# A change to a kernel

A Trainium2 kernel in raw Bass. Each change is traced through the code before it is run; then its result is given, and at the end why.

## The inputs

From the reference program:

~~~python
D_MODEL = 2048
BATCH = 1
SEQ = 512
DEPTH = 1
MEM_LEN = 256
EPS = 1e-6
HG_HEADS = 6
HG_DK = 128
HG_DV = 128
HG_WIDTH = HG_HEADS * HG_DK
HG_CHUNK = 64
DIL_GROUPS = ((128, 1), (512, 4), (2048, 16))
DIL_HEADS_PER_GROUP = 4
DIL_HEADS = DIL_HEADS_PER_GROUP * len(DIL_GROUPS)
DIL_HEAD_DIM = 64
DIL_WIDTH = DIL_HEADS * DIL_HEAD_DIM
DIL_QBLOCK = 128
ALIBI_MAX = 8.0
MEM_HEADS = 4
MEM_HEAD_DIM = 128
MEM_WIDTH = MEM_HEADS * MEM_HEAD_DIM
N_BRANCH = 3
MIX_WIDTH = HG_WIDTH + DIL_WIDTH + MEM_WIDTH
N_IN = 5 * HG_WIDTH + 3 * DIL_WIDTH + MEM_WIDTH + N_BRANCH * D_MODEL
PEER_HEADS = 8
PEER_NKEYS = 128
PEER_N_EXPERTS = PEER_NKEYS * PEER_NKEYS
PEER_HALF = 128
PEER_QDIM = 2 * PEER_HALF
PEER_TOPK = 16
PEER_TBLOCK = 64
kernel_name = "hybrid_hgrn2_dilated_mem_peer_encoder"
_drawn_inputs = setup_inputs
def setup_inputs(seed: int = 0) -> dict:
    key = jax.random.key(seed)
    ks = jax.random.split(key, 20)
    f32 = jnp.float32
    def nrm(k, shape, scale):
        return jax.random.normal(k, shape, f32) * scale
    D = D_MODEL
    return {
        "x": nrm(ks[0], (BATCH, SEQ, D), 1.0),
        "mem": nrm(ks[1], (BATCH, MEM_LEN, D), 1.0),
        "g_mix": 1.0 + nrm(ks[2], (DEPTH, D), 0.02),
        "w_in": nrm(ks[3], (DEPTH, D, N_IN), D ** -0.5),
        "b_gate": nrm(ks[4], (DEPTH, N_BRANCH * D), 0.02),
        "lb_fwd_logits": nrm(ks[5], (DEPTH + 1, HG_WIDTH), 0.1),
        "lb_bwd_logits": nrm(ks[6], (DEPTH + 1, HG_WIDTH), 0.1),
        "g_hgrn": 1.0 + nrm(ks[7], (DEPTH, HG_DV), 0.02),
        "w_mem_kv": nrm(ks[8], (DEPTH, D, 2 * MEM_WIDTH), D ** -0.5),
        "g_mem": 1.0 + nrm(ks[9], (DEPTH, D), 0.02),
        "w_up": nrm(ks[10], (DEPTH, MIX_WIDTH, D), MIX_WIDTH ** -0.5),
        "w_out": nrm(ks[11], (DEPTH, D, D), D ** -0.5),
        "g_ffn": 1.0 + nrm(ks[12], (DEPTH, D), 0.02),
        "w_peer_q": nrm(ks[13], (DEPTH, D, PEER_HEADS * PEER_QDIM), D ** -0.5),
        "peer_sub_keys": nrm(ks[14], (DEPTH, 2, PEER_NKEYS, PEER_HALF), PEER_HALF ** -0.5),
        "peer_u": nrm(ks[15], (DEPTH, PEER_N_EXPERTS, D), D ** -0.5),
        "peer_v": nrm(ks[16], (DEPTH, PEER_N_EXPERTS, D), 0.5),
        "g_final": 1.0 + nrm(ks[17], (D,), 0.02),
    }
def setup_inputs(seed=0):
    import zlib
    import numpy as np
    out = dict(_drawn_inputs(seed))
    spreads = {}
    factors = {'b_gate': 5.08, 'g_hgrn': 14.327, 'g_mem': 7.655, 'g_final': 7.988, 'g_ffn': 3.147}
    for name, (base, spread) in spreads.items():
        noise = np.random.default_rng([zlib.crc32(name.encode()), seed]).standard_normal(out[name].shape)
        drawn = base * np.exp(spread * noise) if base else spread * noise
        out[name] = __import__('jax').numpy.asarray(drawn.astype(out[name].dtype))
    for name, factor in factors.items():
        out[name] = (out[name] * factor).astype(out[name].dtype)
    return out
~~~

## The kernel

This version passes the check below. Parts that the changes do not touch are left out, as marked.

~~~python
from contextlib import ExitStack
import concourse.bass as bass
from concourse import mybir
ALU = mybir.AluOpType
ACT = mybir.ActivationFunctionType
F32 = mybir.dt.float32
F32R = mybir.dt.float32r
U32 = mybir.dt.uint32
I32 = mybir.dt.int32
AX_X = mybir.AxisListType.X
P = 128
D = 2048
KT = D // P
T = 512
TT = T // P
# ... lines 16 to 18 left out
HG = 6
DIL_G = 3
DIL_S = 2
MH = 4
PH = 8
TOPK = 16
NK = 128
LEVELS = [64, 32, 16, 8, 4, 2, 1]
HT = 8
HW = HT * P
DMW = T + 3 * P
# ... lines 30 to 39 left out
N_GATE = 3 * KT
# ... lines 41 to 51 left out
TD = T - P
TG = TD // P
# ... lines 54 to 58 left out
PAIRS_FROM = U_1 + U_2 + 2
PAIRS = (NK - PAIRS_FROM) // 2
SEVEN = ["11", "s2", "12", "s3", "s1", "22", "s4"]
TH = T // 2
assert PAIRS % 4 == 0 and 2 * PAIRS_FROM % 4 == 0
# ... lines 64 to 66 left out
C_ID, C_ONE, C_DM = 0, P, 2 * P
# ... lines 68 to 79 left out
    def __init__(self, sem, names, base=0):
        self.sem, self.names, self.n = sem, list(names), len(names)
# ... lines 82 to 88 left out
    def at(self, name, it=0):
        return it * self.n + (self.base + self.where[name])
    def wait(self, eng, name, it=0):
# ... lines 92 to 103 left out
def mem_names():
# ... lines 105 to 113 left out
    dve += steps(("mx", "nm"), 0) + steps(("mx", "nm"), 1) + steps(("rc", "sp"), 0)
    for k, (h, tt) in enumerate(u):
        dve += steps(("rc", "sp"), k + 1) + [f"ev{h}{tt}"] + ([f"ov{h - 1}"] if h and tt == 0 else [])
# ... lines 117 to 130 left out
SCATTERS = [(tt, TOPK * h + k) for h in range(PH) for tt in range(TG) for k in range(TOPK)]
# ... lines 132 to 134 left out
def dil_names():
# ... lines 136 to 138 left out
    def weights(q):
        return [f"{s}{q}" for s in ("zs", "z", "rz", "w")] + [f"sp{q}{g}" for g in range(3)]
# ... lines 141 to 176 left out
def encoder_block_kernel(nc, x_t, mem_t, const, level_mask, params, sub_keys_t,
                         w_kv, w_in, w_up, w_out, w_pq, w_u, w_v, out_t):
    ctx = ExitStack()
    with ctx:
        def sb(name, shape, dt=F32):
            return ctx.enter_context(nc.sbuf_tensor(name, shape, dt))
        def sem(name):
            return ctx.enter_context(nc.semaphore(name))
# ... lines 185 to 188 left out
        res_dram = dram("residual_scratch", [KT, P, T])
        act_dram = dram("gelu_scratch", [NK, P, T])
        gates_dram = dram("gate_matrix_scratch", [NK, P, TD])
# ... lines 192 to 195 left out
        xhi = sb("x_hi", [P, KT, T], F32R)
        xlo = sb("x_lo", [P, KT, T], F32R)
# ... lines 198 to 215 left out
        psum = ctx.enter_context(nc.psum_tensor("banks", [P, 8, T], F32))
        bank = [psum[:, b] for b in range(8)]
        y_sparse = psum[:, 4:8].rearrange("p a b -> p (a b)")
# ... lines 219 to 246 left out
        sub_keys_in = sem("sub_keys_in")
        acc2_free = sem("acc2_free")
        score_done = sem("score_done")
        score_saved = sem("score_saved")
        gate_exp = sem("gate_exp")
        gate_soft = sem("gate_soft")
        zeros_made = sem("zeros_made")
# ... lines 254 to 260 stand in the diff
        hid_hi = sem("hid_hi")
        hid_lo = sem("hid_lo")
        y_added = sem("y_added")
        result_out = sem("result_out")
        v_moved = [sem(f"v_moved{b}") for b in range(4)]
        sparse_index = sem("sparse_index")
        act_in = [sem(f"act_in{b}") for b in range(P // HID_BLOCK)]
# ... lines 268 to 276 left out
        pair_lo = sem("pair_lo")
        pair_done = sem("pair_product_done")
# ... lines 279 to 339 left out
        mhi = xlo[:, :, 0:MEM]
        mlo = xlo[:, :, MEM:2 * MEM]
# ... lines 342 to 394 left out
        sel = a(3, TT, P)
# ... lines 396 to 398 left out
        tab = cst[:, C_DM:C_DM + 3 * DMW]
        i16 = tab[:, 0:128].bitcast(U32).rearrange("p (a b c) -> p a b c", a=TT, b=2)
        i16f = tab[:, 128:256].rearrange("p (a b c) -> p a b c", a=TT, b=2)
        best = tab[:, 256:320].rearrange("p (a b) -> p a b", a=TT)
        pos = tab[:, 320:384].bitcast(U32).rearrange("p (a b) -> p a b", a=TT)
        phi = tab[:, 384:448].bitcast(U32).rearrange("p (a b) -> p a b", a=TT)
        plo = tab[:, 448:512].bitcast(U32).rearrange("p (a b) -> p a b", a=TT)
        phif = tab[:, 512:576].rearrange("p (a b) -> p a b", a=TT)
        plof = tab[:, 576:640].rearrange("p (a b) -> p a b", a=TT)
        bsum = tab[:, 768:800]
        brcp = tab[:, 800:832]
        skt = tab[:, 1024:1024 + 2 * NK].rearrange("p (a b) -> p a b", a=2)
# ... lines 411 to 414 left out
        for n in ("t2", "t1", "t4"):
            operand_t[n] = [nc.alloc_sbuf_tensor_at(f"{n}_{part}", [P, HT, TH], F32R,
                                                    offset=arena_at + 4 * (a.at + k * HT * TH))
                            for k, part in enumerate(("hi", "lo"))]
            summed_t[n] = [a(HT, TH) for _ in range(2)]
        z75 = carve(a.at + TG * T, 2, TH)
        sums = {n: v.rearrange("p a b -> p (a b)").rearrange("p (k e) -> p k e", e=P) for n, v in
                (("s2", early_a[:]), ("s3", early_b[:, 0:2]), ("s1", early_b[:, 4:6]))}
        sums["s4"] = sums["s2"]
# ... lines 424 to 435 stand in the diff
        per_token = [tab[:, 4 * TD + P * k:4 * TD + P * k + P] for k in range(5)]
        v_index, act_index = (per_token[k].bitcast(U32) for k in range(2))
        gate_sparse, act_sparse, hid_sparse = per_token[2:5]
        gate_index = tab[:, 4 * TD + 5 * P:4 * TD + (5 + TG) * P].bitcast(U32).rearrange("p (a b) -> p a b", a=TG)
        gate_place = sw.rearrange("p a b c -> p (a b c)")[:, 0:TG * P].rearrange("p (a b) -> p a b", a=TG)
        mxs = small[:, 0:8]
        rms = [small[:, 24 + TT * r:24 + TT * r + TT] for r in range(4)]
        one_over_d, epsilon = small[:, 74:75], small[:, 75:76]
        dsl = small[:, 8:14]
        dmx, dnm, ddd, ded, dsum = ([small[:, 80 + 32 * u + 4 * k:83 + 32 * u + 4 * k] for u in range(2)]
                                    for k in range(5))
        dzs, dw = (small[:, 16 + 4 * k:19 + 4 * k] for k in range(2))
        dmm, dz, drz = (small[:, 44 + k:45 + k] for k in range(3))
        hpar = small[:, 56:60]
        hdec = small[:, 60:68].rearrange("p (d t) -> p d t", d=2)
# ... lines 451 to 456 stand in the diff
        def operand_number(i, u, name):
            return 28 * i + (7 * u + SEVEN.index(name) + 1)
        def operand_slot(u, name):
            return (7 * u + SEVEN.index(name)) % 4
        def operand_source(name):
            return raw[raw_of[name]][:] if name in raw_of else sums[name]
        dil_tiles = mix_dram[0:HG].rearrange("(g s) p t -> s p g t", s=2)
        block = ctx.enter_context(nc.Block())
        @block.sync
        def _(sp):
            def stream(w, first):
                skip = 4 if first == 0 else 0
                for s in range(skip):
                    sp.dma_start(raw[s][:], w[s]).then_inc(w_loaded[s], 16)
                with sp.Fori(skip // 4, w.shape[0] // 4) as i:
                    for s in range(4):
                        sp.wait_ge(w_lo_made, 4 * i + (first + s - 3))
                        sp.dma_start(raw[s][:], w[4 * i + s]).then_inc(w_loaded[s], 16)
            zeros = early_b[:].rearrange("p a b -> p (a b)").rearrange("p (j t) -> p j t", j=HT)
            row_pieces = v_rows.rearrange("(jb jl i) (kt d) -> jb kt i jl d", jl=HT, i=P, d=P)
            def stream_and_move(w, first, pieces):
                for n in range(w.shape[0]):
                    s = n % 4
                    sp.wait_ge(w_lo_made, first + n - 3)
                    sp.dma_start(raw[s][:], w[n]).then_inc(w_loaded[s], 16)
                    if w is w_in and n in range(24, 40):
                        sp.wait_ge(zeros_made, 1)
                        sp.dma_start(gates_dram[HT * (n - 24):HT * (n - 23)].rearrange("j p t -> p j t"), zeros)\
                            .then_inc(gates_zeroed, 16)
                    if n < len(pieces):
                        q = pieces[n]
                        if q >= 4:
                            sp.wait_ge(v_moved[q % 4], 16 * (q // 4))
                        sp.dma_start(row_pieces[q // KT, q % KT], w_v[q]).then_inc(v_moved[q % 4], 16)
            def load_pair(i):
                def load(name, half):
                    sp.dma_start(raw[raw_of[name]][:], w_u[4 * i + (2 * PAIRS_FROM + half)])\
                        .then_inc(w_loaded[raw_of[name]], 16)
                if isinstance(i, int) and i == 0:
                    for s, name in enumerate(("11", "12", "21", "22")):
                        sp.wait_ge(w_lo_made, 2 * (C_U + PAIRS_FROM) + s - 3)
                        load(name, s)
                else:
                    sp.wait_ge(pair_sum, 4 * i + 3)
                    load("11", 0)
                    load("21", 2)
                    sp.wait_ge(pair_sum, 4 * i + 4)
                    load("12", 1)
                    sp.wait_ge(pair_lo, 7 * i + 6)
                    load("22", 3)
# ... lines 507 to 519 stand in the diff
                        sp.dma_start(raw[s][:], w[4 * i + s]).then_inc(w_loaded[s], 16)
            m = p = 0
            for w in (w_kv, w_in, w_up, w_out, w_pq):
                if any(w is x for x in (w_in, w_up, w_out)):
                    count = min(w.shape[0], 2 * NK - p)
                    stream_and_move(w, m, range(p, p + count))
                    p += count
                else:
# ... lines 528 to 532 left out
            with sp.Fori(1, PAIRS) as i:
# ... lines 534 to 536 left out
        def _(pool):
            def low_halves(first, end):
                with pool.Fori(first // 4, end // 4) as i:
                    for s in range(4):
                        pool.wait_ge(w_hi_made, 4 * i + (s + 1))
                        nc.gpsimd.tensor_tensor(wlo[s][:], raw[s][:], whi[s][:], ALU.subtract).then_inc(w_lo_made, 1)
            def odd_tiles(r, src, his, lows):
                for k in range(1, KT, 2):
                    norm[r][0].wait(pool, f"hi{k}")
                    odd_low[r].done(nc.gpsimd.tensor_tensor(lows[:, k], src[:, k], his[:, k], ALU.subtract), f"lo{k}")
# ... lines 547 to 550 left out
            odd_tiles(2, y, xhi, xlo)
            low_halves(2 * C_PQ + 4, 2 * (C_U + PAIRS_FROM))
            gate_values = gates_dram.rearrange("j i (t o) -> (j i t) o", o=1)
            def add_gate(tt, e):
# ... lines 555 to 557 left out
                if e % TOPK == 0 and e:
                    pool.wait_ge(gates_added[tt], 16 * e)
                nc.gpsimd.indirect_dma_start(gate_values, bass.IndirectOffsetOnAxis(gate_index[:, tt, e:e + 1], 0),
                                             sel[:, 2, tt, e:e + 1], None, compute_op=ALU.add)\
                    .then_inc(gates_added[tt], 16)
# ... lines 563 to 583 left out
            for q in range(2 * NK):
                m = 2 * C_V + 4 + q
                if m < HALVES:
                    pool.wait_ge(w_hi_made, m + 1)
                    nc.gpsimd.tensor_tensor(wlo[m % 4][:], raw[m % 4][:], whi[m % 4][:], ALU.subtract)\
# ... lines 589 to 592 left out
        def _(act):
            A = nc.scalar
            def round_half(q, s, first=False):
# ... lines 596 to 598 left out
                A.activation(whi[s][:], raw[s][:], ACT.Copy).then_inc(w_hi_made, 1)
            def ahead(n, i, per, part):
                m = 2 * n + 4 + part
# ... lines 602 to 633 left out
            def norm_hi(r, src, k, out):
                norm[r][1].wait(act, f"xn{k}")
                norm[r][0].done(A.activation(out, src, ACT.Copy), f"hi{k}")
# ... lines 637 to 653 left out
            for c in range(N_KV):
# ... lines 655 to 658 left out
                A.activation(kvm[:, c], acc[c % 2][:, 0:MEM], ACT.Copy).then_inc(acc_free, 1)
# ... lines 660 to 665 left out
                if c >= 4:
                    for k in range(4 * c - 16, 4 * c - 12):
                        norm_hi(1, src_x[:, k], k, xhi[:, k])
            norm[1][1].wait(act, f"lo{KT - 1}")
            with act.Fori(0, N_MQ // 2) as i:
                for u in range(2):
                    ahead(C_MQ + u, i, 2, 0)
                    chunk_ready(C_MQ + u, i, 2)
                    A.activation(qm[:, 2 * i + u], acc[u][:], ACT.Copy).then_inc(acc_free, 1)
                    ahead(C_MQ + u, i, 2, 1)
            def gate_chunk_out(n, i, per, b, waited):
                act.wait_ge(gate_out[b], waited + 16)
                A.activation(gst[:, b], acc[n % 2][:], ACT.Copy).then_inc(acc_free, 1)
# ... lines 679 to 702 left out
            for i in range(DIL_S):
# ... lines 704 to 712 left out
                for c in range(N_DIL):
# ... lines 714 to 720 left out
                    A.activation(in_order(qkv[:, c // 3, c % 3]), by_class(acc[n % 2]), ACT.Copy,
# ... lines 722 to 725 left out
                for q in range(len(TRIPLES)):
                    for g in range(1, 3):
                        dp.wait(act, f"pt{q}2", i)
                        da.done(A.activation(ptd[:, q % 2, TT - 1 + g], dil_turned(g), ACT.Copy), f"ev{q}{g}")
# ... lines 730 to 749 left out
            def hg_head(p, v, last=False):
# ... lines 751 to 753 left out
                for c in range(N_HGC - 1):
# ... lines 755 to 758 left out
                    if c == 0:
                        hd.wait_iterations(act, i)
                        A.activation(hq, a_[:], ACT.Copy).then_inc(acc_free, 1)
                    elif c == 1:
                        A.activation(hv, a_[:], ACT.Copy).then_inc(acc_free, 1)
# ... lines 764 to 770 left out
                for x in range(2 * N_HG_GATES + 2):
                    n = first + N_HGC - 1 + x // 2
                    final = last and x == 2 * N_HG_GATES + 1
# ... lines 774 to 776 left out
                    if x == 1:
                        chunk_ready(n, p, per)
                        A.activation(hgt, acc[n % 2][:], ACT.Copy)
# ... lines 780 to 803 left out
                    if x == 12:
                        hp.wait(act, "o", i)
                        hd.wait(act, "sb0", i)
                        if last:
# ... lines 808 to 821 left out
                if not last:
# ... lines 823 to 826 left out
            def mix_high(k):
# ... lines 828 to 831 left out
                A.activation(xhi[:, k], mix_tile(k), ACT.Copy).then_inc(mix_hi, 1)
# ... lines 833 to 844 left out
            def merge_tile(u, i, last):
                if not last:
# ... lines 847 to 853 left out
                if not last:
# ... lines 855 to 862 left out
            for k in range(KT):
# ... lines 864 to 866 left out
                A.activation(xhi[:, k], merged[:, k], ACT.Copy).then_inc(merged_hi, 1)
                if k == 1:
                    ahead(C_UP + 1, E2, 2, 1)
            def out_tile(u, i, last):
                if not last:
# ... lines 872 to 877 left out
                act.dma_start(res_dram[2 * i + u], y[:, 2 * i + u]).then_inc(residual_out, 16)
# ... lines 879 to 887 left out
            for k in range(KT):
                norm_hi(2, y[:, k], k, xhi[:, k])
            norm[2][1].wait(act, f"lo{KT - 2}")
            odd_low[2].wait(act, f"lo{KT - 1}")
            def save_scores(u, i):
                act.wait_ge(score_done, 2 * i + (u + 1))
                A.activation(scores[:, :, 2 * i + u], bank[2 + u][:].rearrange("p (a b) -> p a b", a=TT), ACT.Copy)\
                    .then_inc(score_saved, 1)
            def query_chunk(u, i):
                chunk_ready(C_PQ + u, i, 2)
                A.activation(qpt[:, u], acc[u][:], ACT.Copy).then_inc(acc2_free, 1)
# ... lines 899 to 933 left out
            A.activation(sel[:, 2], sel[:, 2], ACT.Exp).then_inc(gate_exp, 1)
            expert_chunks(U_1, U_2)
            def operand_hi(i, u, name):
# ... lines 937 to 941 left out
                if isinstance(n, int) and n <= 4:
                    act.wait_ge(half_done, 2 * (C_U + PAIRS_FROM) + n - 4)
                else:
                    act.wait_ge(pair_done, n - 4)
                A.activation(whi[operand_slot(u, name)][:], operand_source(name), ACT.Copy).then_inc(pair_hi, 1)
# ... lines 947 to 956 left out
            def quarter_sums_hi():
                for k, n in enumerate(("t1", "t2", "t4")):
                    act.wait_ge(t_step, T_READY[k])
                    A.activation(operand_t[n][0][:], summed_t[n][1], ACT.Copy).then_inc(t_hi, 1)
            def third_sum_hi():
                act.wait_ge(half_done, 2 * (C_U + PAIRS_FROM) - 1)
                for k in range(2):
                    A.activation(xhi[:, 4 * k:4 * k + 4, TH:T], t3_parts[k], ACT.Copy).then_inc(t_hi, 1)
            quarter_sums_hi()
            last_chunk_ahead(PAIRS_FROM - 2, ("11", "s2"))
            last_chunk_ahead(PAIRS_FROM - 1, ("12", "s3"), third_sum_hi)
            def load_gates(s, r):
                act.dma_start(gsb[:, r], gates_dram[bass.ds(8 * s + 4 * r, 4)].rearrange("j p t -> p j t"))\
                    .then_inc(gates_read[r], 16)
            def load_gelu(s, k):
# ... lines 972 to 978 stand in the diff
                    load_gelu((k + 4) // 8, (k + 4) % 8)
            def value_hi(s):
# ... lines 981 to 989 stand in the diff
                def result(j):
                    act.wait_ge(pair_out, 16 * i + (4 * (u + 1) + j))
# ... lines 992 to 1017 stand in the diff
                        act.wait_ge(hid_product, k + 1)
                        load_gelu(0, k + 4)
# ... lines 1020 to 1039 stand in the diff
                gelu(eg.rearrange("p a b -> p (a b)")[:, TH:3 * TH], eg.rearrange("p a b -> p (a b)")[:, TH:3 * TH])
# ... lines 1041 to 1053 stand in the diff
            for r in range(2):
                load_gates(1, r)
            for b in range(2):
                act.wait_ge(gelu_out[b], 16 * (NK // 2) + 16)
            def sub_block(s, par, prepare, more):
                for x in range(KT):
                    if prepare and x in PREPARED_AT:
                        k = PREPARED_AT.index(x)
                        hidden(s + 1, k, 1 - par)
                        if k < 4:
                            load_gelu(s + 1, k + 4)
                        elif more:
                            load_gelu(s + 2, k - 4)
                        if more and k % 4 == 3:
                            load_gates(s + 2, k // 4)
                    m = 2 * C_V + KT * par + x + 4
                    if isinstance(s, int) and s == 15:
                        if x == 0:
                            act.wait_ge(rows_added, P)
                            for c in range(4):
                                A.activation(saved[:, T * c:T * c + T], bank[4 + c], ACT.Copy).then_inc(sparse_saved, 1)
# ... lines 1075 to 1077 left out
                        square_tile(3, yv, x, T)
                    elif isinstance(s, int):
# ... lines 1080 to 1090 left out
            for k in range(0, KT, 2):
                norm[3][1].wait(act, f"xn{k + 1}")
                act.dma_start(out_t[k:k + 2].rearrange("k p t -> p k t"), yv[:, k:k + 2]).then_inc(result_out, 16)
            act.wait_ge(result_out, 16 * (KT // 2))
        @block.vector
        def _(dve):
# ... lines 1097 to 1103 left out
            dve.sem_inc(pair_lo, 7)
# ... lines 1105 to 1132 left out
            for d in range(2):
                for l in range(2):
                    link(V.tensor_tensor(sh[:, d, l], lgt[:, d, l], mx[:, d], ALU.subtract))
            def norm_rest(r, src, width, gcol, his=None, lows=None):
# ... lines 1137 to 1142 left out
                def lo(k):
                    na_.wait(dve, f"hi{k}")
                    nd_.done(V.tensor_tensor(lows[:, k], src[:, k], his[:, k], ALU.subtract), f"lo{k}")
# ... lines 1146 to 1169 left out
            norm_rest(1, src_x, T, P_MIX, xhi, xlo)
# ... lines 1171 to 1189 left out
            def mem_weights(k):
                if k < len(units):
# ... lines 1192 to 1195 left out
                    md.done(V.tensor_scalar(pm[:, u], pm[:, u], mxs[:, 6 + u:7 + u], None, ALU.mult), f"sp{n}")
# ... lines 1197 to 1227 left out
            table_step(V.tensor_scalar(apart, place, small[:, 78:79], None, ALU.subtract))
# ... lines 1229 to 1237 left out
            for s in range(4):
                same = slice(32 * s, 32 * s + 32)
                table_step(V.tensor_copy(wide[same, same], apart[same, same]))
            for i in range(DIL_S):
# ... lines 1242 to 1249 left out
                def maxima(q):
# ... lines 1251 to 1265 left out
                    dd.done(V.tensor_scalar(ddd[u], dmx[u], dmm, None, ALU.subtract), f"dd{q}")
                def weights(q):
# ... lines 1268 to 1277 left out
                    for g in range(3):
                        lo, hi = (P * v for v in key_tiles(g, TRIPLES[q][0]))
                        dd.done(V.tensor_scalar(pd[:, u, g, lo:hi], pd[:, u, g, lo:hi], dw[:, g:g + 1], None,
                                                ALU.mult), f"sp{q}{g}")
# ... lines 1282 to 1310 left out
            def hg_head(pair, v, last=False):
                i = 2 * pair + v
                hd.done(V.tensor_copy(hpar, lbt[:, i]), "par")
                for d in range(2):
                    dve.wait_ge(acc_free, pair * (2 * N_H) + (C_H + N_H * v + 2 + d + 3))
# ... lines 1316 to 1331 left out
                def level_diff(l):
                    L = LEVELS[l]
                    for d in range(2):
# ... lines 1335 to 1339 left out
                        hd.done(V.tensor_tensor(o, b, ref.unsqueeze(3).broadcast_to([P, TT, P // (2 * L), 2 * L]),
                                                ALU.subtract), f"t{l}{d}")
# ... lines 1342 to 1349 left out
                for l in range(7):
# ... lines 1351 to 1356 left out
                    def half(ap, odd):
                        return ap.rearrange("p (m c) -> p m c", c=2 * L)[:, :, L * odd:L * odd + L]
                    b = l % 2
                    hd.done(V.tensor_tensor(half(hql[:, b], 1), half(hq, 1), half(he[:, 0], 1), ALU.mult), f"qo{l}")
                    hd.done(V.tensor_tensor(half(hql[:, b], 0), half(hq, 0), half(he[:, 1], 0), ALU.mult), f"qe{l}")
                    hd.done(V.tensor_tensor(half(hkl[:, b], 0), half(hk[:, 0], 0), half(he[:, 0], 0), ALU.mult), f"ke{l}")
                    hd.done(V.tensor_tensor(half(hkl[:, b], 1), half(hk[:, 1], 1), half(he[:, 1], 1), ALU.mult), f"ko{l}")
                    if l:
                        keep_level(l - 1)
                for d in range(2):
                    ha.wait(dve, "eo6", i)
                    hd.done(V.tensor_tensor(ht[:, d].rearrange("p (a b) -> p a b", a=TT),
                                            hb[:, d, :, 1 - d:P + 1 - d],
                                            hb[:, d, :, P:P + 1].broadcast_to([P, TT, P]), ALU.subtract), f"ts{d}")
# ... lines 1371 to 1396 left out
                if last:
# ... lines 1398 to 1400 left out
                if last:
# ... lines 1402 to 1412 left out
            def mix_low(k):
                dve.wait_ge(mix_hi, k + 1)
                V.tensor_tensor(xlo[:, k], mix_tile(k), xhi[:, k], ALU.subtract).then_inc(mix_lo, 1)
            with dve.Fori(0, HG // 2 - 1) as pair:
                for v in range(2):
                    hg_head(pair, v)
# ... lines 1419 to 1424 left out
            def merged_low(k):
                dve.wait_ge(merged_hi, k + 1)
                V.tensor_tensor(xlo[:, k], merged[:, k], xhi[:, k], ALU.subtract).then_inc(merged_lo, 1)
            def merge_tile(u, i, last=False):
                j = 2 * i + u
                between = merged_low if last else (lambda k: None)
# ... lines 1431 to 1436 left out
                if last:
                    V.memset(nrm, 0.0).then_inc(summed[2], 1)
                dve.wait_ge(half_done, 4 * i + (2 * C_UP + 2 * u + 2))
                between(0)
                between(1)
                up.done(V.tensor_tensor(umul[:, 0], gt[:, u, 0], bk[0][:], ALU.mult), "m2")
                between(2)
                up.done(V.tensor_tensor(umul[:, 1], gt[:, u, 2], bk[2][:], ALU.mult), "m3")
                between(3)
                up.wait(dve, "m2", j)
                up.done(V.tensor_tensor(merged[:, 2 * i + u], merged[:, 2 * i + u], umul[:, 0], ALU.add), "a1")
                between(4)
# ... lines 1449 to 1457 left out
            def residual_tile(u, i, last=False):
# ... lines 1459 to 1462 left out
                if not last:
# ... lines 1464 to 1473 left out
            norm_rest(2, y, T, P_FFN, xhi, xlo)
            with dve.Fori(0, PH) as i:
# ... lines 1476 to 1513 left out
                tk.done(V.tensor_tensor(sel[:, 2, :, bass.ds(TOPK * i, TOPK)], best,
                                        best[:, :, 0:1].broadcast_to([P, TT, TOPK]), ALU.subtract), "sub")
# ... lines 1516 to 1521 left out
                for p, f in ((0, phif), (1, plof)):
# ... lines 1523 to 1530 left out
                    tk.done(V.reduce_sum(sel[:, p, :, bass.ds(TOPK * i, TOPK)], eq2, AX_X), f"out{p}")
            dve.wait_ge(gate_exp, 1)
            e = sel[:, 2].rearrange("p a (h k) -> p (a h) k", k=TOPK)
# ... lines 1534 to 1543 left out
            for t in range(TG):
                index_step(3 + t, V.tensor_scalar(small[:, 68 + t:69 + t], small[:, 79:80], float(P * t), None, ALU.add))
            index_step(6, V.scalar_tensor_tensor(gate_place, sel[:, 1, 0:TG], float(P), sel[:, 0, 0:TG],
                                                 ALU.mult, ALU.add))
            for t in range(TG):
                index_step(7 + t, V.tensor_scalar(gate_place[:, t], gate_place[:, t], float(TD), small[:, 68 + t:69 + t],
                                                  ALU.mult, ALU.add))
            index_step(10, V.tensor_copy(gate_index, gate_place))
            index_step(11, V.tensor_scalar(small[:, 78:79], small[:, 79:80], float(TD), None, ALU.add))
            index_step(12, V.scalar_tensor_tensor(hid_sparse, sel[:, 1, TT - 1], float(P), sel[:, 0, TT - 1],
# ... lines 1554 to 1557 left out
            index_step(16, V.tensor_copy(gate_sparse, sel[:, 2, TT - 1]))
# ... lines 1559 to 1563 left out
            def quarter(v, a_, b):
                return v[:, HT * a_:HT * a_ + HT, TH * b:TH * b + TH]
            (h11, h12, h21, h22), (l11, l12, l21, l22) = ([quarter(v, a_, b) for a_ in range(2) for b in range(2)]
                                                          for v in (xhi, xlo))
            other = summed_t["t4"][0]
            quarter_step(V.tensor_tensor(other, l22, l12, ALU.subtract))
            for k, part in enumerate(t3_parts):
                four = slice(4 * k, 4 * k + 4)
                quarter_step(V.tensor_tensor(part, h22[:, four], h12[:, four], ALU.subtract))
                quarter_step(V.tensor_tensor(part, part, other[:, four], ALU.add))
            t1, t2, t4 = (summed_t[n][1] for n in ("t1", "t2", "t4"))
            quarter_step(V.tensor_tensor(other, l12, l11, ALU.subtract))
            quarter_step(V.tensor_tensor(t1, h12, h11, ALU.subtract))
            quarter_step(V.tensor_tensor(t1, t1, other, ALU.add))
            assert step[0] == T_READY[0]
            quarter_step(V.tensor_tensor(t2, h22, t1, ALU.subtract))
            quarter_step(V.tensor_tensor(t2, t2, l22, ALU.add))
            assert step[0] == T_READY[1]
            quarter_step(V.tensor_tensor(t4, h21, t2, ALU.subtract))
            quarter_step(V.tensor_tensor(t4, t4, l21, ALU.add))
            assert step[0] == T_READY[2]
            for k, n in enumerate(("t1", "t2", "t4")):
                dve.wait_ge(t_hi, k + 1)
                V.tensor_tensor(operand_t[n][1][:], summed_t[n][1], operand_t[n][0][:], ALU.subtract).then_inc(t_lo, 1)
            def third_sum_low():
                for k in range(2):
                    dve.wait_ge(t_hi, 4 + k)
                    V.tensor_tensor(xlo[:, 4 * k:4 * k + 4, TH:T], t3_parts[k], xhi[:, 4 * k:4 * k + 4, TH:T],
                                    ALU.subtract).then_inc(t_lo, 1)
# ... lines 1593 to 1595 left out
            def weight_sum(i, u, k):
# ... lines 1597 to 1600 left out
                if k == 2:
                    weights_in(i, u, "11")
                    dve.wait_ge(pair_sum, 16 * i + (4 * (u + 1) + 1))
                    ins = V.tensor_tensor(sums["s2"], sums["s1"], a11, ALU.subtract)
                if k == 3:
                    ins = V.tensor_tensor(sums["s3"], a11, a21, ALU.subtract)
                if k == 4:
                    weights_in(i, u, "12")
                    ins = V.tensor_tensor(sums["s4"], a12, sums["s2"], ALU.subtract)
                ins.then_inc(pair_sum, 1)
            def operand_lo(i, u, name):
                dve.wait_ge(pair_hi, operand_number(i, u, name))
                s = operand_slot(u, name)
                V.tensor_tensor(wlo[s][:], operand_source(name), whi[s][:], ALU.subtract).then_inc(pair_lo, 1)
            weight_sum(0, 0, 1)
            weight_sum(0, 0, 2)
            operand_lo(0, 0, "11")
            weight_sum(0, 0, 3)
            operand_lo(0, 0, "s2")
# ... lines 1620 to 1626 stand in the diff
                    dve.wait_ge(pair_out, 16 * i + (4 * (u + 1) + j))
                def stored(b):
                    dve.wait_ge(gelu_out[b], 64 * i + 16 * (PAIRS_FROM // 2 + u) + 16)
                def add(out, x, banks):
                    V.tensor_tensor(out, x, banks, ALU.add).then_inc(pair_out, 1)
                def both(b):
                    return bank[b][:].rearrange("p (z t) -> p z t", z=2)
                following = (i + 1, 0) if u == 3 else (i, u + 1)
                operand_lo(i, u, "s1")
                weight_sum(i, u, 4)
                operand_lo(i, u, "22")
                done(3)
                dve.wait_ge(pair_copied, 4 * i + (u + 2))
                dve.wait_ge(pair_gelu, 12 * i + (3 * u + 1))
                add(z6_c11, first_product.unsqueeze(1).broadcast_to([P, 2, TH]), both(5))
# ... lines 1642 to 1648 stand in the diff
                    weight_sum(*following, 2)
                done(5)
                result(1)
                add(z75, z6_c11[:, 0:1].broadcast_to([P, 2, TH]), both(6))
# ... lines 1653 to 1666 stand in the diff
                if not last:
                    operand_lo(*following, "s3")
            def product(s, k):
                dve.wait_ge(gates_read[k // 4], 16 * s + 16)
# ... lines 1671 to 1695 stand in the diff
                    block = slice(e, e + HID_BLOCK)
                    dve.wait_ge(act_in[e // HID_BLOCK], 16 * HID_BLOCK)
                    V.tensor_tensor(hid_sparse[:, block], act_sparse[:, block], gate_sparse[:, block], ALU.mult)\
                        .then_inc(sparse_index, 1)
                    dve.wait_ge(sparse_index, N_INDEX + 1 + e // HID_BLOCK)
                if e == 0:
                    V.tensor_scalar(y_sparse, rows[:, 0], hid_sparse[:, 0:1], None, ALU.mult).then_inc(rows_added, 1)
                else:
                    dve.wait_ge(rows_added, e)
                    V.scalar_tensor_tensor(y_sparse, rows[:, e % ROW_BUFS], hid_sparse[:, e:e + 1], y_sparse,
                                           ALU.mult, ALU.add).then_inc(rows_added, 1)
# ... lines 1707 to 1714 stand in the diff
                    if s:
                        dve.wait_ge(y_added, q + 1 - KT)
                    if s == 15 and x == 0:
                        dve.wait_ge(sparse_turned, 1)
                        for k in range(KT):
                            ins = V.tensor_tensor(yv[:, k, TD:T], yv[:, k, TD:T],
                                                  y_sparse[:, P * k:P * k + P], ALU.add)
                        ins.then_inc(sparse_saved, 1)
                        dve.wait_ge(sparse_saved, 5)
                    V.tensor_tensor(yv[:, x, 0:TD], yv[:, x, 0:TD], bank[x % 4][:, 0:TD], ALU.add).then_inc(y_added, 1)
                    if s < 15 and x - 1 in PREPARED_AT:
                        low_part(s + 1, PREPARED_AT.index(x - 1), (s + 1) % 2)
# ... lines 1727 to 1730 left out
            norm_rest(3, yv, T, P_FIN)
        @block.tensor
        def _(pe):
# ... lines 1734 to 1736 left out
            def half(m, s, out, tiles, k0, first, last, his=xhi, los=xlo, ready=None, width=T):
                pe.wait_ge(w_lo_made, m + 1)
                for k in tiles:
# ... lines 1740 to 1742 left out
                    f, e = first and k == tiles[0], last and k == tiles[-1]
# ... lines 1744 to 1747 left out
            def chunk_half(n, i, per, x, width=T, halves=1, **operands):
                s = (2 * n + x) % 4
                ins = half(i * (2 * per) + (2 * n + x), s, acc[n % 2][:, 0:width], list(range(8)), 8 * x, x == 0,
# ... lines 1751 to 1760 left out
            def mean_of_squares(r, width, sums):
                last = square_slot(r, KT - 1, width)
                pe.wait_ge(summed[r], sums)
                pe.wait_ge(squared[r], KT)
                for tt in range(width // P):
                    for s, part in enumerate((nrm, last)):
                        ins = M.matmul(norm_bank(r)[:, tt:tt + 1], part[:, P * tt:P * tt + P], one_over_d,
# ... lines 1768 to 1825 left out
            for k, (h, tt) in enumerate(units):
# ... lines 1827 to 1832 left out
                md.wait(pe, f"sp{h}{tt}")
# ... lines 1834 to 1843 left out
            for i in range(DIL_S):
                first = C_D + i * N_D
                def scores_of(q):
                    tt, a_ = TRIPLES[q]
                    r = slice(64 * a_, 64 * a_ + 64)
# ... lines 1849 to 1875 left out
                for q, (tt, a_) in enumerate(TRIPLES):
# ... lines 1877 to 1881 left out
                    for g in range(3):
                        dd.wait(pe, f"sp{q}{g}", i)
# ... lines 1884 to 1909 left out
            def hg_head(p, v):
# ... lines 1911 to 1922 left out
                for x in range(2 * N_HG_GATES + 2):
# ... lines 1924 to 1955 left out
                    if x == 12:
                        hd.wait(pe, "sb0", i)
                        for tt in range(TT):
                            o = bank[6][:, P * tt:P * tt + P]
                            cols = slice(P * tt, P * tt + P)
# ... lines 1961 to 1973 left out
            def merge_half(u, i, x, halves=1, ready=None):
                bk = [b[:] for b in bank[3 * u:3 * u + 3]]
                m = 4 * i + (2 * C_UP + 2 * u + x)
                if x == 0:
                    up.wait(pe, "m3", 2 * i + (u - 2))
                    half(m, 2 * u, bk[1], range(HG), 0, True, True, ready=ready)
                    ins = half(m, 2 * u, bk[2], range(HG, HT), 0, True, False, ready=ready)
                else:
                    half(m, 2 * u + 1, bk[2], range(2), HT, False, True, ready=ready)
                    ins = half(m, 2 * u + 1, bk[0], range(2, HT), HT, True, True, ready=ready)
# ... lines 1984 to 2000 left out
            def scores_of(u, i):
                pe.wait_ge(acc2_free, 2 * i + (u + 3))
                if u or not isinstance(i, int):
# ... lines 2004 to 2034 left out
            def product_of(i, u, name, out, k0, b0, his=xhi, los=xlo):
                pe.wait_ge(pair_lo, operand_number(i, u + 1, name))
                s = operand_slot(u, name)
                cols = slice(b0, b0 + TH)
# ... lines 2039 to 2043 left out
                ins.then_inc(pair_done, 1)
            def pair(i, u):
                def result(j):
                    pe.wait_ge(pair_out, 16 * i + (4 * u + j))
                pe.wait_ge(pair_copied, 4 * i + (u + 1))
                product_of(i, u, "11", bank[4][:, 0:TH], 0, 0)
                pe.wait_ge(t_lo, 2)
                result(1)
                product_of(i, u, "s2", bank[5][:, 0:TH], 0, 0, *operand_t["t2"])
                product_of(i, u, "12", bank[5][:, TH:T], HT, 0)
                pe.wait_ge(t_lo, 5)
                result(3)
                product_of(i, u, "s3", bank[6][:, 0:TH], 0, TH)
                product_of(i, u, "s1", bank[6][:, TH:T], 0, 0, *operand_t["t1"])
                result(4)
                product_of(i, u, "22", bank[7][:, 0:TH], 0, 0, *operand_t["t4"])
                product_of(i, u, "s4", bank[7][:, TH:T], HT, TH)
            with pe_loop(0, PAIRS // 4 - 1) as i:
                for u in range(4):
                    pair(i, u)
            for u in range(4):
                pair(PAIRS // 4 - 1, u)
            pe.sem_inc(half_done, 4 * PAIRS)
            pe.wait_ge(acc2_free, 2 * PH + PAIRS_FROM + 2)
            def sub_block_products(s, par):
                first = isinstance(s, int) and s == 0
                for x in range(KT):
# ... lines 2071 to 2074 left out
                    if isinstance(s, int) and s == 15 and x == 2:
# ... lines 2076 to 2080 left out
                    half(m, (2 * C_V + x) % 4, bank[x % 4][:, 0:TD], list(range(8)), 8 * par, True, True, width=TD,
# ... lines 2082 to 2114 left out
def kernel(**inputs):
# ... lines 2116 to 2131 left out
    gates = w_in[:, 5 * HG * P + 18 * P + MH * P:].reshape(D, N_GATE, P)
    g = N_MEM_GATES
    order = [mq, gates[:, :g].reshape(D, -1)]
    for s in range(DIL_S):
        order += [dil[:, :, :, s].reshape(D, -1), gates[:, g:g + N_DIL_GATES].reshape(D, -1)]
        g += N_DIL_GATES
    for h in range(HG):
        order += [hg[:, :, h].reshape(D, -1), gates[:, g:g + N_HG_GATES].reshape(D, -1)]
# ... lines 2140 to 2165 left out
~~~

## The check

Each version is built for the chip and then run in the instruction-level simulator with its race detector on. The run must end, and the outputs must be finite and agree with the reference within bounds. A version can fail by a data race, a semaphore race, a deadlock, NaN or inf, wrong values, a read of memory that it has not written, or a refusal by the build. The simulator fills memory that was never written with NaN and refuses most reads of bytes that still belong to an earlier tile. The race detector takes semaphore waits and drains, with what follows from them, as order. Queue order serves between TensorE's matmuls and transposes, except in the row-tile case below; on another engine it does not order a compute instruction's write after an earlier compute instruction's read, whatever the distance. It also counts as data races, when nothing orders them, two engines on one PSUM bank and 32-partition quadrant, reads included; two matmuls from different row tiles of one tiling mode into one bank and quadrant; and two Pool instructions in which different Q7 cores both read or both write the same 16 partitions, the cores being counted from each operand's start partition. A wait on an engine's compute instruction covers its earlier compute instructions. Most reads of SBUF or PSUM bytes last written under another tensor's name are refused, padding included.

## Change 1, to the kernel above

~~~diff
--- before.py
+++ after.py
@@ -254,7 +254,7 @@
         gates_zeroed = sem("gate_matrix_zeroed")
         gates_added = [sem(f"gates_added{t}") for t in range(TG)]
         gelu_out = [sem(f"gelu_out{b}") for b in range(2)]
-        residual_in = sem("residual_in")
+        residual_in = [sem(f"residual_in{k}") for k in range(TT)]
         gates_read = [sem(f"gate_matrix_in{b}") for b in range(2)]
         gelu_in = [sem(f"gelu_in{b}") for b in range(4)]
         hid_product = sem("hid_product")
@@ -424,12 +424,13 @@
         t3_parts = [tab[:, 0:4 * TH].rearrange("p (k t) -> p k t", k=4),
                     early_b[:, 2:4].rearrange("p a b -> p (a b)").rearrange("p (k t) -> p k t", k=4)]
         z6_c11 = cst[:, C_SCAN:C_SCAN + 2 * TH].rearrange("p (z t) -> p z t", z=2)
-        first_product = tab[:, 3 * TD:3 * TD + TH]
+        first_product = sel[:, 0, 0:2].rearrange("p a b -> p (a b)")
         quads = eg.rearrange("p a b -> p (a b)").rearrange("p (h c t) -> p c h t", h=2, c=2)
         a = Area(2 * T)
         yv = a(KT, T)
         rows = a(ROW_BUFS, D)
         htmp = lmask[:].rearrange("p a b -> p (a b)").bitcast(F32)[:, 0:2 * TD].rearrange("p (u t) -> p u t", u=2)
+        htmp_first = psum[:, 2:4, 0:TD]
         gsb = early_b[:].rearrange("p a b -> p (a b)").rearrange("p (r j t) -> p r j t", r=2, j=4)
         agb = tab[:, 0:4 * TD].rearrange("p (a b) -> p a b", a=4)
         saved = rows[:, 0]
@@ -451,6 +452,8 @@
         bgc = small[:, 68:74].rearrange("p (u b) -> p u b", u=2)
         lbs = small[:, 80:160]
         gate_cols = gate_dram.rearrange("(b j) p t -> j p b t", b=3)
+        def products(s):
+            return htmp_first if isinstance(s, int) and s == 0 else htmp
         raw_of = {"11": 0, "12": 1, "21": 2, "22": 3}
         pair_load = (2 * (C_U + PAIRS_FROM)) // 4
         last_pair = PAIRS - 1
@@ -507,13 +510,28 @@
             def stream_values(w, first):
                 def load(s):
                     sp.dma_start(raw[s][:], w[s]).then_inc(w_loaded[s], 16)
+                def gates(r):
+                    sp.dma_start(gsb[:, r], gates_dram[4 * r:4 * r + 4].rearrange("j p t -> p j t"))\
+                        .then_inc(gates_read[r], 16)
+                def residual(part):
+                    four = slice(TT * part, TT * part + TT)
+                    sp.dma_start(yv[:, four], res_dram[four].rearrange("k p t -> p k t")).then_inc(residual_in[part], 16)
                 sp.wait_ge(pair_sum, 4 * PAIRS + 3)
                 load(0)
                 load(2)
+                for t in range(TG):
+                    sp.wait_ge(gates_added[t], 16 * P)
+                sp.wait_ge(pair_lo, 7 * PAIRS + 4)
+                gates(0)
+                sp.wait_ge(pair_lo, 7 * PAIRS + 5)
+                gates(1)
                 sp.wait_ge(pair_sum, 4 * PAIRS + 4)
                 load(1)
                 sp.wait_ge(pair_lo, 7 * PAIRS + 6)
                 load(3)
+                sp.wait_ge(pair_done, 7 * PAIRS - 2)
+                for part in range(TT):
+                    residual(part)
                 with sp.Fori(1, w.shape[0] // 4) as i:
                     for s in range(4):
                         sp.wait_ge(w_lo_made, 4 * i + (first + s - 3))
@@ -972,7 +990,7 @@
                 act.dma_start(agb[:, k % 4], act_dram[8 * s + k, :, 0:TD]).then_inc(gelu_in[k % 4], 16)
             def hidden(s, k, half):
                 act.wait_ge(hid_product, 8 * s + (k + 1))
-                A.activation(xhi[:, 8 * half + k, 0:TD], htmp[:, k % 2], ACT.Copy).then_inc(hid_hi, 1)
+                A.activation(xhi[:, 8 * half + k, 0:TD], products(s)[:, k % 2], ACT.Copy).then_inc(hid_hi, 1)
             def hidden_first(k):
                 hidden(0, k, 0)
                 if k >= 2:
@@ -981,9 +999,6 @@
                 act.wait_ge(w_loaded[s], 16 * (2 * C_V // 4) + 16)
                 act.wait_ge(pair_done, 7 * PAIRS - 3 + s)
                 A.activation(whi[s][:], raw[s][:], ACT.Copy).then_inc(w_hi_made, 1)
-            def load_residual(part):
-                act.dma_start(yv[:, HT * part:HT * part + HT], res_dram[HT * part:HT * part + HT].rearrange("k p t -> p k t"))\
-                    .then_inc(residual_in, 16)
             def pair(i, u, last=False):
                 def done(j):
                     act.wait_ge(pair_done, 28 * i + (7 * u + j))
@@ -992,26 +1007,16 @@
                 def gelu(out, src):
                     A.activation(out, src, ACT.Gelu).then_inc(pair_gelu, 1)
                 following = (i + 1, 0) if u == 3 else (i, u + 1)
-                if last:
-                    for t in range(TG):
-                        act.wait_ge(gates_added[t], 16 * P)
-                    act.wait_ge(pair_lo, 7 * PAIRS + 4)
-                    load_gates(0, 0)
                 done(1)
                 act.wait_ge(pair_out, 16 * i + (4 * u + 1))
                 A.activation(first_product, bank[4][:, 0:TH], ACT.Copy).then_inc(pair_copied, 1)
                 operand_hi(i, u, "s1")
                 operand_hi(i, u, "22")
-                if last:
-                    load_residual(0)
-                    act.wait_ge(pair_lo, 7 * PAIRS + 5)
-                    load_gates(0, 1)
                 operand_hi(i, u, "s4")
                 result(1)
                 act.wait_ge(gelu_out[0], 64 * i + 16 * (PAIRS_FROM // 2 + u) + 16)
                 gelu(quads[:, 0, 0], z6_c11[:, 1])
                 if last:
-                    load_gelu(0, 3)
                     act.sem_inc(w_hi_made, 4 * PAIRS)
                     value_hi(0)
                     for k in range(2):
@@ -1020,20 +1025,16 @@
                     hidden_first(0)
                     hidden_first(1)
                     value_hi(1)
-                    load_residual(1)
-                    hidden_first(2)
+                    for k in range(2, 8):
+                        hidden_first(k)
+                    value_hi(2)
+                    value_hi(3)
                 else:
                     operand_hi(*following, "11")
                     operand_hi(*following, "s2")
                 result(3)
                 gelu(quads[:, 1, 1], quads[:, 1, 1])
-                if last:
-                    hidden_first(3)
-                    value_hi(2)
-                    hidden_first(4)
-                    hidden_first(5)
-                    value_hi(3)
-                else:
+                if not last:
                     operand_hi(*following, "12")
                     operand_hi(*following, "s3")
                 result(4)
@@ -1041,13 +1042,10 @@
                 act.wait_ge(pair_gelu, 12 * i + (3 * (u + 1) + 3))
                 for b in range(2):
                     act.dma_start(act_dram[8 * i + (PAIRS_FROM + 2 * u + b)].rearrange("p (h t) -> p h t", h=2), quads[:, b])                        .then_inc(gelu_out[b], 16)
-                if last:
-                    hidden_first(6)
-                    hidden_first(7)
             with act.Fori(0, PAIRS // 4 - 1) as i:
                 for u in range(4):
                     pair(i, u)
-            for k in range(3):
+            for k in range(4):
                 load_gelu(0, k)
             for u in range(4):
                 pair(PAIRS // 4 - 1, u, u == 3)
@@ -1620,7 +1618,7 @@
             third_sum_low()
             operand_lo(0, 0, "12")
             operand_lo(0, 0, "s3")
-            def pair(i, u, last=False, between=lambda k: None):
+            def pair(i, u, last=False, between=lambda: None):
                 def done(j):
                     dve.wait_ge(pair_done, 28 * i + (7 * u + j))
                 def result(j):
@@ -1642,7 +1640,7 @@
                 operand_lo(i, u, "s4")
                 if last:
                     dve.sem_inc(w_lo_made, 4 * PAIRS)
-                    between(0)
+                    between()
                 else:
                     operand_lo(*following, "11")
                     weight_sum(*following, 1)
@@ -1653,14 +1651,10 @@
                 stored(1)
                 result(2)
                 add(quads[:, 1, 1], z75[:, 0], bank[6][:, TH:T])
-                if last:
-                    between(1)
-                else:
+                if not last:
                     weight_sum(*following, 3)
                     operand_lo(*following, "s2")
                     operand_lo(*following, "12")
-                if last:
-                    between(2)
                 done(7)
                 stored(0)
                 add(eg.rearrange("p a b -> p (a b)")[:, TH:3 * TH].rearrange("p (z t) -> p z t", z=2), z75, both(7))
@@ -1671,25 +1665,24 @@
                 dve.wait_ge(gelu_in[k % 4], 32 * s + 16 * (k // 4 + 1))
                 if not (isinstance(s, int) and s == 0 and k < 2):
                     dve.wait_ge(hid_lo, 8 * s + (k - 1))
-                V.tensor_tensor(htmp[:, k % 2], agb[:, k % 4], gsb[:, k // 4, k % 4], ALU.mult).then_inc(hid_product, 1)
+                V.tensor_tensor(products(s)[:, k % 2], agb[:, k % 4], gsb[:, k // 4, k % 4], ALU.mult)\
+                    .then_inc(hid_product, 1)
             def low_part(s, k, half):
                 dve.wait_ge(hid_hi, 8 * s + (k + 1))
-                V.tensor_tensor(xlo[:, 8 * half + k, 0:TD], htmp[:, k % 2], xhi[:, 8 * half + k, 0:TD], ALU.subtract)\
+                V.tensor_tensor(xlo[:, 8 * half + k, 0:TD], products(s)[:, k % 2], xhi[:, 8 * half + k, 0:TD], ALU.subtract)\
                     .then_inc(hid_lo, 1)
-            def first_hidden(part):
-                if part == 0:
-                    product(0, 0)
-                    product(0, 1)
-                for k in ((), (0, 1), (2, 3, 4, 5))[part]:
+            def first_hidden():
+                product(0, 0)
+                product(0, 1)
+                for k in range(8):
                     low_part(0, k, 0)
-                    product(0, k + 2)
+                    if k < 6:
+                        product(0, k + 2)
             with dve.Fori(0, PAIRS // 4 - 1) as i:
                 for u in range(4):
                     pair(i, u)
             for u in range(4):
                 pair(PAIRS // 4 - 1, u, u == 3, first_hidden)
-            for k in range(6, 8):
-                low_part(0, k, 0)
             def add_row(e):
                 dve.wait_ge(rows_in[e % ROW_BUFS], 16 * (e // ROW_BUFS) + 16)
                 if e % HID_BLOCK == 0:
@@ -1707,8 +1700,8 @@
             for s in range(16):
                 for x in range(KT):
                     q = KT * s + x
-                    if s == 0 and x % HT == 0:
-                        dve.wait_ge(residual_in, 16 * (x // HT) + 16)
+                    if s == 0 and x % TT == 0:
+                        dve.wait_ge(residual_in[x // TT], 16)
                     if s < 15 and x in PREPARED_AT:
                         product(s + 1, PREPARED_AT.index(x))
                     dve.wait_ge(half_done, 2 * C_V + q + 1)
~~~

### Trace

1. Hunks in order.
- `residual_in` becomes 4 semaphores.
- `first_product` moves from `tab[:, 1152:1408]` to `sel[:, 0, 0:2]` (256 floats). New `htmp_first = psum[:, 2:4, 0:384]`, banks 2 and 3.
- `products(s)` picks `htmp_first` for s = 0.
- SP takes over the two gate loads into `gsb` and four residual loads into `yv`, with waits on `gates_added`, `pair_lo`, `pair_done`.
- ACT `hidden` reads `products(s)`. `load_residual` is removed. The last `pair` loses its gate and residual loads and `load_gelu(0, 3)`. `hidden_first(2..7)`, `value_hi(2)` and `value_hi(3)` move before `result(3)`. The prologue loads gelu tiles 0..3.
- DVE `between()` runs all eight products and low parts at once, after `operand_lo(i, u, "s4")`. The residual waits become one per 4 tiles.

2. Numbering. PE waits `pair_lo >= operand_number(i, u+1, name)` and `pair_lo` starts at 7. For the last pair (index PAIRS-1), low part j is `7*PAIRS + j`, with j = 1..7 for 11, s2, 12, s3, s1, 22, s4. Product j completes at `pair_done = 7*PAIRS - 7 + j`.

3. Gate loads on SP. `gsb[:, 0]` covers `early_b[:, 0:3]` if its rows are 512 wide (1536 floats); it overlaps `sums["s3"]`. `gsb[:, 1]` overlaps `sums["s1"]`. The waits `7*PAIRS+4` (low of s3) and `+5` (low of s1) cover the DVE reads, and through `pair_hi` the ACT reads. The writer of `gates_dram` is covered by `gates_added[t] >= 16*P`. Each `gates_read[r]` still gets one DMA for s = 0. ACT's `load_gates(1, r)` follows `hidden_first(7)`, which waits for `hid_product >= 8`, so the first load was consumed before the second is issued.

4. Residual loads. The old first half was issued after `operand_hi(.., "22")`, which waits `pair_done >= n-4` = 7P-1-4 = 7P-5. The old second half came after `value_hi(1)`, which waits 7P-2. All parts now wait 7P-2, product s1, the last reader of `operand_t["t1"]`. Product 22 (7P-1) still reads `operand_t["t4"]` after that. Order in the arena is t2, t1, t4, each 2·8·256 = 4096 floats, against 8192 floats for `yv` from `Area(2*T)`. The start of the t-area is left out. In the old code the whole of `yv` was issuable at 7P-2, and the new wait is equal or later for every byte. Each part has its own semaphore, and DVE waits `residual_in[x // 4] >= 16` at x = 0, 4, 8, 12.

5. Does `first_product` in `sel[:, 0, 0:2]` destroy live data? `sel[:, 0]` is last read by `index_step(6)` and `index_step(12)` on DVE. Pool's `add_gate` reads only `sel[:, 2]`. ACT's first write follows `quarter_sums_hi`, which waits on `t_step`, and those DVE instructions come after the index steps; a wait covers earlier instructions. Between pairs, the write waits `pair_out >= 16i+4u+1`, the previous pair's first `add`. The read waits `pair_copied`. Both directions are closed.

6. `load_gelu(0, 3)` early. `agb[:, 3]` = `tab[:, 1152:1536]` no longer holds `first_product`. `t3_parts[0]` is `tab[:, 0:1024]`, and `per_token` starts at 1536. `skt` (1024..1280) was last read by the score matmuls, which ACT waited on through `score_done`. `gelu_in[3]` reaches 16 here and 32 after `hidden_first` loads tile 7.

7. Banks 2 and 3, DVE against ACT, same bank. The Trainium skill, "PSUM — Partial Sum Buffer", states that two engines on one bank and quadrant collide, reads included. For bank k%2 the chain runs as follows:
- `product(0,k)` writes the bank.
- `hidden` waits `hid_product >= k+1`, then reads.
- `low_part` waits `hid_hi >= k+1`, then reads.
- `product(0,k+2)` waits `hid_lo >= (k+2)-1 = k+1`, then writes.

For k = 0: hid_product 1, hid_hi 1, hid_lo 1, product 2. For k = 5: product 7 waits `hid_lo >= 6`, the low part of k = 5. Even k uses bank 2 and odd k bank 3, so concurrent work lies in different banks. `low_part` has one PSUM input and the writes are fp32, so the operands are legal. `product(1,0)` and `product(1,1)` use `htmp`, with waits 7 and 8 on `hid_lo`.

8. Banks 2 and 3 against PE. The pair products use banks 4..7. Earlier users were the scores, read by ACT before `pair_hi` increments that DVE waits on. Later, `sub_block_products` writes `bank[x % 4]`, so banks 2 and 3 at x = 2, 3. The last DVE reads are `low_part(0,6)` (bank 2) and `low_part(0,7)` (bank 3). The half at x = 0 consumes `xlo` tiles 0..7 and therefore needs `hid_lo >= 8` through its `ready` argument, whose lines are left out. PE also reaches x = 0 only after product 7. Matmuls issue in order behind that wait, so x = 2 is ordered after both reads.

9. Moved writes of `xhi[:, 0:8, 0:384]` and `xlo`: can PE still be reading them? Product 11 reads tiles 0..7, columns 0:256. Product s3 (j = 4) reads tiles 0..7, columns 256:512. Products 12 and s4 read tiles 8..15. On ACT, `operand_hi("s4")` waits `7P-4` and `value_hi(0)` waits `7P-3`, which is product s3. All `hidden_first` calls follow. On DVE, `low_part` waits on `hid_hi`, so the order carries over to `xlo`.

10. Deadlock? ACT's `value_hi(0)` needs product s3. On PE that needs `result(3)` = `pair_out >= 16i+4u+3`, which with the offset of 4 is the previous pair's third add, already done. DVE blocks in `between()` after issuing the low of s4, so every `pair_lo` value PE needs exists. Products 22 and s4 need the previous pair's fourth add. `value_hi(2)` and `value_hi(3)` need 7P-1 and 7P, reachable without the last pair's later adds.
- `value_hi(1)` needs `load(1)`, which SP now issues after `gates(1)`. That waits for the low of s1, issued before `between()`.
- `weight_sum(.., 4)` also precedes `between()`.
- `product(0,0)` needs `gates(0)`, which depends on Pool's scatters.
- `product(0,4)` needs `gelu_in[0] >= 32`, from `load_gelu(0,4)` after `hid_product >= 1`.
- `product(0,6)` needs `load_gelu(0,6)`. `hidden_first(2)` issues `load_gelu((k+4)//8, (k+4)%8)` = (0,6), after `hidden(0,2)`. DVE issues `low_part(0,2)` and `product(0,4)` before reaching product 6, so no cycle forms.

11. `agb` reuse. `hidden_first(4)` loads (1,0) into slot 0 after `hid_product >= 5`, which covers product 4, the reader of that slot. `act_dram[8..11]` comes from dense chunks stored well before; ACT's wait on `gelu_out[0]` precedes the loads, and the old loads of (1,0) and (1,1) sat at most one result later. ACT no longer waits on `gates_added`, but it inherits that order through `hid_product` before `load_gates(1, r)`.

12. Weighing. No printed line leaves a conflict open. The riskiest new access is the DVE and ACT use of banks 2 and 3. It is closed among those two engines by `dve.wait_ge(hid_lo, 8 * s + (k - 1))` and `hid_hi`, and against PE by the data wait of the first value product. The remaining exposure lies in the unprinted arena layout under `yv` and in an unprinted use of banks 2 and 3. The forecast is a pass.

Verdict before the run: it passes the check (chance of passing: 77 in 100).

### Result

The version passed the check.

## Why change 1 passed

A near version failed with a semaphore race:

~~~text
SemaphoreRace: DVE (I-10362) waits for semaphore $150 residual_in >= 16, which can be met by SP (I-1340) (incremented it to 16) and also by SP (I-1343) (incremented it to 64): on hardware the wait may pass after either.
~~~

From that version to this one:

~~~diff
--- before.py
+++ after.py
@@ -255,5 +255,5 @@
         gates_added = [sem(f"gates_added{t}") for t in range(TG)]
         gelu_out = [sem(f"gelu_out{b}") for b in range(2)]
-        residual_in = sem("residual_in")
+        residual_in = [sem(f"residual_in{k}") for k in range(TT)]
         gates_read = [sem(f"gate_matrix_in{b}") for b in range(2)]
         gelu_in = [sem(f"gelu_in{b}") for b in range(4)]
@@ -516,5 +516,5 @@
                 def residual(part):
                     four = slice(TT * part, TT * part + TT)
-                    sp.dma_start(yv[:, four], res_dram[four].rearrange("k p t -> p k t")).then_inc(residual_in, 16)
+                    sp.dma_start(yv[:, four], res_dram[four].rearrange("k p t -> p k t")).then_inc(residual_in[part], 16)
                 sp.wait_ge(pair_sum, 4 * PAIRS + 3)
                 load(0)
@@ -1702,5 +1702,5 @@
                     q = KT * s + x
                     if s == 0 and x % TT == 0:
-                        dve.wait_ge(residual_in, 16 * (x // TT) + 16)
+                        dve.wait_ge(residual_in[x // TT], 16)
                     if s < 15 and x in PREPARED_AT:
                         product(s + 1, PREPARED_AT.index(x))
~~~

The weak place is the residual load. SP issues `residual(part)` four times in a row with no wait between them. In the near version all four did `.then_inc(residual_in, 16)`, and DVE waited `16 * (x // TT) + 16`, which is 16 at x = 0.

The message names that wait (I-10362). It can be met by I-1340 (to 16) and by I-1343 (to 64 = 4·16), likely `residual(0)` and `residual(3)`. The Trainium skill, "DMA: Bandwidth & Descriptors", gives the rule and agrees with the message: when DMAs in flight share a semaphore, a later one's increments can fill the count before the earlier data has landed. The add into `yv[:, x, 0:TD]` could then read stale bytes.

In this version each `residual_in[part]` has one DMA, so `dve.wait_ge(residual_in[x // TT], 16)` means that those four tiles have landed.

The kernel before the change shared `residual_in` between two ACT loads. It was likely protected because DVE first waited on `gelu_in` for tiles that ACT loaded after `load_residual(1)`, and that page says an increment lands after earlier writes of its SDMA engine (not run). No printed wait gives SP's loads such cover at x = 0.

On banks 2 and 3, DVE and ACT are kept apart by the chain `hid_product`, `hid_hi`, `hid_lo`.

On a chip. No chip run of this version is shown, and a pass in the simulator leaves that open.

The trace in hindsight. One slip stands in step 1: `hidden_first(2)` already stood before `result(3)`, so only `hidden_first(3)` to `hidden_first(7)`, `value_hi(2)` and `value_hi(3)` moved across it; the verdict does not rest on that. Step 4 held the deciding line, "Each part has its own semaphore", but did not give the rule, and step 12 ranked banks 2 and 3 above it.

Several steps rested on left-out lines:
- step 4 on the arena layout under `yv`, argued from the old code;
- steps 5 and 10 on the offset of 4 in `pair_out`;
- step 8 on the `ready` argument;
- step 11 on `PAIRS_FROM`. It named `act_dram[8..11]` but compared old and new order for only (1,0) and (1,1).

The pass settles these doubts, and the unprinted use of banks 2 and 3, for the simulator only.

To carry over. When DMA loads are split or moved to another queue, count the DMAs that can be in flight on each semaphore.
